# A change to a kernel

A Trainium2 kernel in raw Bass for eight cores. Each change is traced through the code before it is run; then its result is given, and at the end why.

## The inputs

From the reference program:

~~~python
D_MODEL = 1024
BATCH = 1
SEQ = 512
DEPTH = 1
NORM_EPS = 1e-6
RW_HEADS = 8
RW_HEAD_DIM = 64
RW_WIDTH = RW_HEADS * RW_HEAD_DIM
DECAY_LORA = 64
AAA_LORA = 64
GATE_LORA = 160
RW_GN_EPS = 64e-5
RW_SHIFT_WIDTH = 3 * RW_WIDTH + DECAY_LORA + AAA_LORA + GATE_LORA
MLA_HEADS = 8
QK_NOPE = 64
QK_ROPE = 32
V_DIM = 64
Q_LORA = 384
KV_LORA = 256
ROPE_BASE = 10000.0
Q_BLOCK = 128
ATTN_SCALE = 1.0 / math.sqrt(QK_NOPE + QK_ROPE)
IN_WIDTH = RW_SHIFT_WIDTH + Q_LORA + KV_LORA + QK_ROPE + 2 * D_MODEL
PEER_HEADS = 8
N_KEYS = 128
N_EXPERTS = N_KEYS * N_KEYS
PEER_TOPK = 16
D_QUERY = 256
TOKEN_BLOCK = 128
kernel_name = "hybrid_rwkv7_mla_peer_block"
~~~

The reference program's inputs, by name, type and shape, before any split over the cores:

~~~text
x: float32 [1, 512, 1024]
positions: int32 [1, 512]
norm1_w: float32 [1024]
w_in: float32 [1024, 4544]
rw_mu: float32 [1824]
rw_w0: float32 [512]
rw_w2: float32 [64, 512]
rw_a0: float32 [512]
rw_a2: float32 [64, 512]
rw_g2: float32 [160, 512]
rw_k_k: float32 [512]
rw_k_a: float32 [512]
rw_r_k: float32 [8, 64]
rw_ln_w: float32 [512]
rw_ln_b: float32 [512]
rw_w_o: float32 [512, 1024]
mla_q_norm_w: float32 [384]
mla_w_uq: float32 [384, 768]
mla_kv_norm_w: float32 [256]
mla_w_ukv: float32 [256, 1024]
mla_qn_nope_w: float32 [64]
mla_qn_pe_w: float32 [32]
mla_kn_nope_w: float32 [64]
mla_kn_pe_w: float32 [32]
mla_w_o: float32 [512, 1024]
w_out: float32 [1024, 1024]
norm2_w: float32 [1024]
peer_w_query: float32 [1024, 2048]
peer_sub_keys: float32 [8, 2, 128, 128]
peer_u: float32 [16384, 1024]
peer_v: float32 [16384, 1024]
~~~

## The kernel

This version passes the check below. Parts that the changes do not touch are left out, as marked.

~~~python
from contextlib import ExitStack
import numpy as np
import concourse.bass as bass
from concourse import mybir
F32 = mybir.dt.float32
F16 = mybir.dt.float16
I32 = mybir.dt.int32
U32 = mybir.dt.uint32
ALU = mybir.AluOpType
ACT = mybir.ActivationFunctionType
AX = mybir.AxisListType
NCORES = 8
P = 128
T = 512
# ... lines 15 to 18 left out
RT = RW // P
C = 64
NCH = T // C
NPR = NCH * RT
HALF = [slice(0, 64), slice(64, 128)]
GN_EPS = 64e-5
Q_LORA, KV_LORA, ROPE = 384, 256, 32
# ... lines 26 to 35 left out
OWN = slice(T - C, T)
# ... lines 37 to 51 left out
def constant_array():
# ... lines 53 to 61 left out
    half = ROPE // 2
# ... lines 63 to 82 left out
    def link(ins):
        n[0] += 1
        ins.then_inc(sem, 1)
        eng.wait_ge(sem, n[0])
    return link
def diagonal(bd, e):
    return bd[HALF[e], :, HALF[e]]
# ... lines 90 to 93 left out
def phase_trunk(nc, k, io):
    ps, own, small = k.ps, OWN, k.small
    fold, ident, ones, head_ones = map(k.const, ("fold_twice", "ident", "ones", "head_ones"))
    fold = fold[:, 0:C]
    head_of = head_ones[:, ::C]
    rope = slice(0, ROPE)
# ... lines 100 to 109 left out
    w2a2, narrow_w = k.view(26, [RW]), {"kpe": k.view(28, [KT, ROPE]), "gd1": k.view(31, [KT, ROPE])}
    raw_own, diff_own, sg, rk = k.view(30, [2, C + 2]), k.view(30 + 132 / 256, [C]), k.view(25, [2, C]), k.view(24, [RT, C])
    kp_own, keep = k.bonus, small[:, 96:100]
    key, v, kvd, kpe, qd = k.key, k.v, k.kvd, k.kpe, k.qd
# ... lines 114 to 117 left out
    bt, kt = k.view(162.25, [NPR, C]), k.view(178.25, [NPR, C])
    GR = 4
    GP = NPR // GR
    AakT, Kt = ([k.view(base + 2 * s, [GP, C]) for s in range(2)] for base in (64, 80))
    Vt = [k.view(88, [GP, C]), k.view(38, [GP, C])]
    ArkT, ArbT, Vt_last = k.view(20, [RT, C]), k.view(24, [RT, C]), k.view(50, [RT, C])
    KV, Bt, RV = k.view(90, [NPR, C]), k.view(114, [NPR, C]), k.view(130, [NPR, C])
    AabT, A_level = k.view(98, [NPR, C]), [k.view(kb, [NPR, C]) for kb in (8, 40, 106, 122, 154.25)]
    Tm, TmT, X = k.view(0, [NPR, C]), k.view(186.25, [NPR, C]), [k.view(138 + 2 * s, [GP, C]) for s in range(2)]
    ST, W, R, SA, tmp = *(k.view(52 + n, [RT, C]) for n in range(4)), k.view(44, [RT, C])
    K, V = k.view(162.25, [PAIRS, T]), k.view(170.25, [TT, HEADS * NOPE])
    down_sq, k_sq = k.view(122, [KVT, T]), [k.view(26, [T]), k.view(194.25, [T])]
    w_ukv, w_uqn, w_uqp = k.view(72, [KVT, 2 * HEADS * NOPE]), k.view(80, [QT, HEADS * NOPE]), k.view(86, [QT, HEADS * ROPE])
    qn, qn_sq, qn_sd, q_bd, qpe = (k.view(64 + kb, shape) for kb, shape in ((0, [PAIRS, C]), (1, [PAIRS, C]), (2, [PAIRS, C]), (3, [PAIRS, P]), (5, [HEADS, C])))
    q_down_sq, q_down_rstd = k.view(128, [QT, C]), k.view(25.5, [C])
    qpe_sq, qpe_sd, turned = (k.view(kb, [HEADS, C]) for kb in (142, 88, 48))
    kpe_sq, kpe_turned = k.view(126, [T]), k.view(48, [T])
    probs, probsT, diag = k.view(138, [2, T]), k.view(142, [2, TT, P]), k.view(45, [2, P])
    mask, oT = k.view(40, [T]), k.view(51, [RT, C])
    mx, nb, rs, ri = (small[:, 80 + 4 * n:84 + 4 * n] for n in range(4))
    y_state, y, dev, dev_sq, yn, yg = (k.view(kb, [RT, C]) for kb in (53, 44, 54, 46, 47, 36))
    y_sum, y_mean, y_var, y_sd, y_rstd = (small[:, 100 + 4 * n:104 + 4 * n] for n in range(5))
    gates, mla_part, rwkv_part, mixed, mixedT = k.view(32, [2, T]), k.view(38, [T]), k.view(138, [T]), k.view(140, [T]), k.view(142, [RT, P])
    xo = k.view(16, [KT, C])
    w_gate = [k.view(kb, [2 * D]) for kb in (56, 178.25, 98, 8, 72, 80, 106, 122)]
# ... lines 143 to 146 left out
    tile_dst = {"wa": wa, "kpe": kpe, "gd0": sg[:, 0], "gd1": sg[:, 1]}
# ... lines 148 to 151 left out
    for j in range(KVT):
        tile_dst[f"kv{j}"] = kvd[:, j]
# ... lines 154 to 169 left out
    def level_mask(name, rows, n):
        m = k.const(name)[rows]
        return m.unsqueeze(1).to_broadcast([m.shape[0], n, C])
    def group(x, g):
        return x[:, g * GP:(g + 1) * GP]
    def bank(n, rows=slice(0, P), cols=GP * C):
        return ps[rows, n, 0:cols].rearrange("p (n t) -> p n t", t=C)
# ... lines 177 to 183 stand in the diff
    with nc.Block() as block:
        S = lambda names: map(k.sem, names.split())
        x_ld, w_ld, gate_ld, w_out_ld = ([k.sem(f"{name}{s}") for s in range(n)] for name, n in (
            ("x_ld", KT // 2), ("w_ld", NRAW), ("gate_ld", KT), ("w_out_ld", KT // 2)))
        small_ld, lora_ld, ukv_ld, up_ld, mask_ld, w_b_ld, w_a_ld = S(
# ... lines 189 to 201 left out
        kK_done, V_done, bB_done, RV_done, KV_done, own_pairs_done = S(
            "kK_done V_done bB_done RV_done KV_done own_pairs_done")
        ak_out, K_out, Vt_out, ab_out, B_out, RV_out, KV_out, ark_out = S(
            "ak_out K_out Vt_out ab_out B_out RV_out KV_out ark_out")
        level_ready, t_out, tt_out, x_done, x_out, t_done, vlast_out = S(
            "level_ready t_out tt_out x_done x_out t_done vlast_out")
# ... lines 208 to 213 left out
        mla_pe, MLA_PE = k.sem("mla_pe"), in_order("down_sums kv_columns kpe_columns kpe_swap q_up qpe_up q_sums qpe_sums qpe_swap")
        mla_act, MLA_ACT = k.sem("mla_act"), in_order("kvd_squares qd_squares kpe_squares kvd_sd kpe_sd qd_sd q_out qpe_out k_sd q_sd qpe_sd")
        mla_dve, MLA_DVE = k.sem("mla_dve"), in_order("down_inverse kvd0 kvd1 qd0 qd1 qd2 kpe_normed kpe k_inverse q qpe_normed qpe")
# ... lines 217 to 220 left out
        def _(sp):
# ... lines 222 to 225 left out
            sp.dma_start(pos[rope], io["positions"].to_broadcast([ROPE, T])).then_inc(small_ld, 16)
            for n, name in enumerate(streamed):
# ... lines 228 to 230 left out
                if n == NRAW - 1:
                    sp.dma_start(w2a2[0:64], io["rw_w2"]).then_inc(lora_ld, 16)
                    sp.dma_start(w2a2[64:128], io["rw_a2"]).then_inc(lora_ld, 16)
                    sp.dma_start(narrow_w["kpe"], io["w_kpe"]).then_inc(lora_ld, 16)
# ... lines 235 to 243 left out
            sp.wait_ge(KV_done, GR)
            sp.dma_start(w_uqn, io["w_uq_nope"]).then_inc(up_ld, 16)
            sp.wait_ge(RV_done, GR)
# ... lines 247 to 256 left out
            sp.wait_ge(mla_pe, MLA_PE["qpe_up"])
# ... lines 258 to 260 left out
            for b in range(2):
                sp.dma_start(k.norm2_rows[HALF[b]], io["norm2_rows"][b:b + 1].to_broadcast([C, T])).then_inc(mask_ld, 16)
# ... lines 263 to 278 left out
            def query_load(l):
                for half in range(2):
                    sp.dma_start(k.w_q[l][half], io["w_q"][l, half]).then_inc(k.w_q_ld[l], 16)
# ... lines 282 to 295 left out
        def _(pe):
            def project(n):
# ... lines 298 to 302 left out
                for f in range(KT):
# ... lines 304 to 306 left out
                    for w, xs in ((w_hi, x_hi), (w_hi, x_lo), (w_lo, x_hi)):
                        last = pe.matmul(ps[0:m, 1 + n % NB, 0:cols.stop - cols.start], w[:, n % NPART, f, 0:m], xs[:, f, cols],
                                         start=f == 0 and w is w_hi and xs is x_hi, stop=f == KT - 1 and w is w_lo)
                last.then_inc(tile_done, 1)
            def columns_of(rows_, out):
                return pe.matmul(out, rows_.to_broadcast([P, out.shape[0]]), ident, start=True, stop=True)
# ... lines 313 to 318 left out
            for t in range(TT):
                last = columns_of(small[:, t:t + 1], ps[:, 7, t * P:(t + 1) * P])
            last.then_inc(rstd_done, 1)
            def down_sums():
                pe.wait_ge(mla_act, MLA_ACT["kpe_squares"])
# ... lines 324 to 327 left out
                for t in range(TT):
                    pe.matmul(ps[:, 7, TT + t:TT + t + 1], kpe_sq[rope, t * P:(t + 1) * P], ones[rope, 0:1], start=True, stop=True)
                for f in range(QT):
                    last = pe.matmul(ps[:, 7, C:2 * C], ones, q_down_sq[:, f], start=f == 0, stop=f == QT - 1)
                last.then_inc(mla_pe, 1)
# ... lines 333 to 349 stand in the diff
                    pe.wait_ge(lora_ld, 96)
                    pe.wait_ge(tw_ready, 1)
                    for j in range(RT):
                        pe.matmul(ps[:, 4 + j], w2a2[0:64, j * P:(j + 1) * P], wa[0:64], start=True, stop=True).then_inc(z_done, 1)
                if name == "k2":
# ... lines 355 to 364 left out
                if name == "r3":
                    pe.wait_ge(inv_ready, 1)
                    for j in range(RT):
                        for t in range(TT):
                            at_ = 8 + (t * RT + j) * 2
                            for e in range(2):
                                last = columns_of(small[:, at_ + e:at_ + e + 1], ps[HALF[e], 4 + j, t * P:(t + 1) * P])
# ... lines 372 to 379 left out
            pe.wait_ge(rk_ready, RT)
            pe.wait_ge(out_ready, NT - 1)
            pe.matmul(ps[:, 2, 0:RT * C], head_ones, rk.rearrange("p j t -> p (j t)"), start=True, stop=True).then_inc(rk_done, 1)
            def products(bank_, stationary, moving, n, s_at, m_at):
                for q in range(n):
# ... lines 385 to 390 stand in the diff
            pe.wait_ge(at_ready, RT)
            pe.wait_ge(kt_ready, 1)
            pe.wait_ge(rt_own_ready, 1)
            pe.wait_ge(bt_ready, 1)
            products(5, kt, k.rt, RT, LAST * RT, 0).then_inc(own_pairs_done, 1)
            products(6, bt, k.rt, RT, LAST * RT, 0).then_inc(own_pairs_done, 1)
            down_sums()
            pe.wait_ge(g_out, 1)
            pe.wait_ge(out_ready, NT)
            for g in range(GR):
# ... lines 401 to 422 stand in the diff
                if g:
# ... lines 424 to 434 stand in the diff
                    pe.wait_ge(V_done, GR)
                    pe.wait_ge(Vt_out, GR)
                    pe.wait_ge(RV_out, GR)
                if j >= 2:
                    pe.wait_ge(k_out, j - 1)
                for f in range(KVT):
                    last = pe.matmul(ps[:, 4 + j % 2], w_ukv[:, f, j * P:(j + 1) * P], kvd[:, f], start=f == 0, stop=f == KVT - 1)
# ... lines 442 to 449 left out
            def q_up():
# ... lines 451 to 455 left out
                last.then_inc(mla_pe, 1)
            def qpe_up():
                pe.wait_ge(k_out, PAIRS - 1)
                for h in range(HEADS):
                    for f in range(QT):
                        last = pe.matmul(ps[rope, 4, h * C:(h + 1) * C], w_uqp[:, f, h * ROPE:(h + 1) * ROPE], qd[:, f], start=f == 0, stop=f == QT - 1)
                last.then_inc(mla_pe, 1)
            def q_sums():
                pe.wait_ge(mla_act, MLA_ACT["q_out"])
                pe.matmul(ps[:, 7, 0:RT * C], head_ones, qn_sq.rearrange("p j t -> p (j t)"), start=True, stop=True).then_inc(mla_pe, 1)
                pe.wait_ge(mla_act, MLA_ACT["qpe_out"])
                pe.wait_ge(k_out, PAIRS)
                pe.matmul(ps[rope, 5], k.const("pe_ones")[rope], qpe_sq[rope].rearrange("p h t -> p (h t)"), start=True, stop=True).then_inc(mla_pe, 1)
            def k_columns(j):
                if j == 0:
                    pe.wait_ge(mla_dve, MLA_DVE["k_inverse"])
                    pe.wait_ge(mla_act, MLA_ACT["qpe_out"])
                if j >= 2:
                    pe.wait_ge(k_ready, j - 1)
                for t in range(TT):
                    at_ = 48 + (j * TT + t) * 2
                    for e in range(2):
                        last = columns_of(small[:, at_ + e:at_ + e + 1], ps[HALF[e], 4 + 2 * (j % 2), t * P:(t + 1) * P])
                last.then_inc(k_inv_done, 1)
            def qpe_swap():
                pe.wait_ge(mla_dve, MLA_DVE["qpe_normed"])
                pe.wait_ge(mla_act, MLA_ACT["qpe_sd"])
                pe.matmul(ps[rope, 7], k.const("rope_swap")[rope], qpe[rope].rearrange("p h t -> p (h t)"), start=True, stop=True).then_inc(mla_pe, 1)
            def v_tile(t):
                if t == 0:
                    pe.wait_ge(ukv_ld, 16)
                    pe.wait_ge(mla_dve, MLA_DVE["qd2"])
                    pe.wait_ge(KV_out, GR)
                elif t == 1:
                    pe.wait_ge(mla_dve, MLA_DVE["kpe"])
                else:
                    pe.wait_ge(v_out, t - 1)
                for f in range(KVT):
                    last = pe.matmul(ps[:, 6 + t % 2], kvd[:, f, t * P:(t + 1) * P], w_ukv[:, f, HEADS * NOPE:], start=f == 0, stop=f == KVT - 1)
# ... lines 495 to 512 left out
            def first_product(n):
# ... lines 514 to 521 left out
                products(n % 2, A_level[level], Tm, GP, g * GP, g * GP).then_inc(x_done, 1)
            def second_product(m):
                g = m % GR
                pe.wait_ge(x_out, m + 1)
                pe.wait_ge(tt_out, m + 1)
                if m >= NX + 2:
                    pe.wait_ge(tt_out, GR + m - 1)
                elif m >= 2:
                    pe.wait_ge(t_out, GR + m - 1)
# ... lines 531 to 536 stand in the diff
                    last = products(2 + m % 2, X[m % 2], TmT, GP, 0, g * GP)
                last.then_inc(t_done, 1)
            for n in range(NX + GR + LAG):
                if n < NX + GR:
                    first_product(n)
# ... lines 542 to 544 left out
            def gate_piece(n):
                f, side = divmod(n, 2)
# ... lines 547 to 550 left out
                if n == 1:
                    pe.wait_ge(mla_dve, MLA_DVE["qpe"])
                for b in range(2):
                    at_ = side * D + b * T
                    last = pe.matmul(ps[HALF[b], 6 + side], xo[:, f], w_gate[f][:, at_:at_ + T], start=f == 0, stop=f == KT - 1)
                last.then_inc(gate_done, 1)
            def scores(j):
                if j == 0:
                    pe.wait_ge(mla_dve, MLA_DVE["q"])
                    pe.wait_ge(k_ready, PAIRS)
                    pe.wait_ge(mla_dve, MLA_DVE["kpe"])
                    pe.wait_ge(mla_dve, MLA_DVE["qpe"])
# ... lines 563 to 565 left out
                pe.matmul(ps[:, 4], qpe[rope, 2 * j:2 * j + 2].rearrange("p h t -> p (h t)"), kpe[rope], start=False, stop=True).then_inc(s_scored, 1)
# ... lines 567 to 587 left out
            for c in range(NCH):
# ... lines 589 to 591 left out
                if c:
                    pe.wait_ge(s_out, c)
                    products(0, at, ST, RT, c * RT, 0).then_inc(r_done, 1)
                    gate_piece(next(pieces))
                    pe.wait_ge(r_out, c)
                products(1, TmT, R if c else RV, RT, c * RT, 0).then_inc(sa_done, 1)
# ... lines 598 to 601 left out
                if c < LAST:
# ... lines 603 to 605 left out
                    products(2, Bt, SA, RT, c * RT, 0).then_inc(s_done, 1)
# ... lines 607 to 612 left out
            pe.wait_ge(vlast_out, 1)
# ... lines 614 to 620 left out
            products(2, ArbT, SA, RT, 0, 0).then_inc(tail_pe, 1)
# ... lines 622 to 638 left out
            for half, bank_ in ((0, 5), (1, 0)):
                pe.wait_ge(tail_dve, TAIL_DVE[f"mixed{half}"])
# ... lines 641 to 658 left out
        def _(act):
            def split_hi(n):
# ... lines 661 to 670 left out
                act.activation(w_hi[:, n % NPART, :, 0:tile_m(name)], tile_raw(name), ACT.Copy, scale=SCALE).then_inc(w_hi_ready, 1)
# ... lines 672 to 678 left out
            act.activation(small[:, 4:8], ps[:, 0, 0:TT], ACT.Sqrt, scale=1.0 / D, bias=k.eps[:, 0:1]).then_inc(rt_ready, 1)
            for n in range(1, NPART - 1):
                split_hi(n)
            for n in range(KT):
                act.wait_ge(xn_ready, n + 1)
                act.activation(x_hi[:, n], xn[:, n], ACT.Copy).then_inc(hi_ready, 1)
            def beside(name):
# ... lines 686 to 688 left out
                if name == "k1":
                    act.wait_ge(lo_ready, KT // 2)
                    act.wait_ge(lo_pool_ready, KT // 2)
                    for j in range(RT):
                        act.wait_ge(z_done, j + 1)
                        act.activation(lw[:, j], ps[:, 4 + j], ACT.Sigmoid, bias=k.vec("rw_w0", j)).then_inc(sw_ready, 1)
                if name == "k2":
                    for j in range(RT):
                        act.wait_ge(za_done, j + 1)
                        act.activation(a[:, j], ps[:, 4 + j], ACT.Sigmoid, bias=k.vec("rw_a0", j)).then_inc(a_ready, 1)
# ... lines 699 to 701 left out
                if name == "k3":
                    act.wait_ge(mix_done, S_AT["k3"] + 1)
                    for j in range(RT):
                        act.activation(kk2[:, j], key[:, j], ACT.Square, scale=k.vec("rw_k_k", j)).then_inc(kk2_ready, 1)
# ... lines 706 to 712 left out
                if name == "r2":
                    act.activation(ex[:, :], ex[:, :], ACT.Exp).then_inc(ex_ready, 1)
                    act.wait_ge(ss_ready, 1)
                    act.activation(small[:, 8:40], small[:, 8:40], ACT.Sqrt).then_inc(norm_ready, 1)
                if name == "r1":
                    act.wait_ge(g_done, 1)
                    act.activation(k.g[:, :, :], own_view(0), ACT.Copy).then_inc(g_out, 1)
                if name == "v1":
                    act.wait_ge(kt_ready, 1)
                    act.wait_ge(bt_ready, 1)
                    act.activation(down_sq[:, :], kvd[:, :], ACT.Square).then_inc(mla_act, 1)
                if name == "q2":
                    act.wait_ge(out_ready, T_AT["q2"] + 1)
                    act.activation(q_down_sq[:, :], qd[:, :], ACT.Square).then_inc(mla_act, 1)
                    act.activation(kpe_sq[rope], kpe[rope], ACT.Square).then_inc(mla_act, 1)
                if name == "r3":
                    act.wait_ge(ang_ready, 2)
                    for table in (k.sin, k.cos):
                        act.activation(table[rope], table[rope], ACT.Sin).then_inc(rope_ready, 1)
            for n, name in enumerate(TILES):
# ... lines 733 to 737 left out
                if name not in shifted:
                    act.activation(tile_dst[name][0:m], out[:, 1:C + 1] if is_own(name) else out, ACT.Copy, scale=1 / SCALE).then_inc(out_ready, 1)
                elif is_own(name):
                    act.activation(raw_own[0:m, raw_slot[name], 0:C + 1], out[:, 0:C + 1], ACT.Copy, scale=1 / SCALE).then_inc(out_ready, 1)
                else:
                    act.activation(raw[raw_slot[name]][:, 1:T + 1], out, ACT.Copy, scale=1 / SCALE).then_inc(out_ready, 1)
                beside(name)
            act.wait_ge(mla_pe, MLA_PE["down_sums"])
            act.activation(small[:, 40:44], ps[:, 7, 0:TT], ACT.Sqrt, scale=1.0 / KV_LORA, bias=k.eps[:, 0:1]).then_inc(mla_act, 1)
            act.activation(small[:, 44:48], ps[:, 7, TT:2 * TT], ACT.Sqrt, scale=1.0 / ROPE, bias=k.eps[:, 0:1]).then_inc(mla_act, 1)
            act.activation(q_down_rstd, ps[:, 7, C:2 * C], ACT.Sqrt, scale=1.0 / Q_LORA, bias=k.eps[:, 0:1]).then_inc(mla_act, 1)
            for g in range(GR):
# ... lines 750 to 756 stand in the diff
                        act.wait_ge(KV_done, g - 1)
                    if first_bank and g == 0:
                        act.wait_ge(decay_ready, 1)
                        act.wait_ge(rt_own_ready, 1)
                    for half in (1, 0):
                        if half == 0:
# ... lines 763 to 771 stand in the diff
                    act.activation(V[:, t], ps[:, 6 + t % 2], ACT.Copy).then_inc(v_out, 1)
                if n in (2, 3, 5, 6):
                    j = (2, 3, 5, 6).index(n)
                    act.wait_ge(k_done, j + 1)
                    if j >= 2:
                        act.wait_ge(k_ss_done, j - 1)
                    act.activation(K[:, j], ps[:, 4 + j % 2], ACT.Copy)
                    act.activation(k_sq[j % 2], ps[:, 4 + j % 2], ACT.Square).then_inc(k_out, 1)
                if n == 7:
                    act.wait_ge(mla_pe, MLA_PE["q_up"])
                    act.activation(qn_sq[:, :], own_view(7), ACT.Square)
                    act.activation(qn[:, :], own_view(7), ACT.Copy).then_inc(mla_act, 1)
                if n == 8:
                    act.wait_ge(mla_pe, MLA_PE["qpe_up"])
                    heads = ps[rope, 4].rearrange("p (h t) -> p h t", t=C)
                    act.activation(qpe_sq[rope], heads, ACT.Square)
                    act.activation(qpe[rope], heads, ACT.Copy).then_inc(mla_act, 1)
                if n == 9:
                    act.wait_ge(k_ss_done, PAIRS)
                    act.activation(small[:, 48:80], ps[:, 6, 0:2 * TT * PAIRS], ACT.Sqrt, scale=1.0 / NOPE, bias=k.eps[:, 0:1]).then_inc(mla_act, 1)
                if n == 11:
                    act.wait_ge(mla_pe, MLA_PE["q_sums"])
                    act.activation(qn_sd[:, :], own_view(7), ACT.Sqrt, scale=1.0 / NOPE, bias=k.eps[:, 0:1]).then_inc(mla_act, 1)
                    act.wait_ge(mla_pe, MLA_PE["qpe_sums"])
                    act.activation(qpe_sd[rope], ps[rope, 5].rearrange("p (h t) -> p h t", t=C), ACT.Sqrt, bias=k.eps[rope, 0:1]).then_inc(mla_act, 1)
            for n in range(NX + GR + LAG):
                if n < NX + GR:
# ... lines 799 to 801 left out
                    act.activation(X[n % 2], bank(n % 2), ACT.Copy).then_inc(x_out, 1)
# ... lines 803 to 809 left out
            def turned_out(j):
# ... lines 811 to 813 left out
                act.activation(probsT[:, j % 2], ps[:, 5].rearrange("p (t c) -> p t c", c=P), ACT.Copy).then_inc(pt_out, 1)
            def heads_out(j):
                act.wait_ge(o_done, j + 1)
                act.activation(oT[:, j], ps[:, 3, 0:C], ACT.Copy).then_inc(o_out, 1)
            act.wait_ge(v_done, TT)
            act.activation(small[:, 126:127], k.eps[:, 0:1], ACT.Exp)
# ... lines 820 to 829 left out
            act.activation(y_state[:, :], own_view(5), ACT.Copy).then_inc(tail_act, 1)
# ... lines 831 to 835 left out
            act.activation(mixedT[:, 2:4], ps[:, 0, 0:2 * P].rearrange("p (i c) -> p i c", c=P), ACT.Copy).then_inc(tail_act, 1)
        @block.vector
        def _(dve):
# ... lines 839 to 859 left out
            dve.reciprocal(small[:, 0:4], small[:, 4:8]).then_inc(rinv_ready, 1)
# ... lines 861 to 863 left out
            for n in range(KT):
                dve.scalar_tensor_tensor(xn[:, n], x[:, n], k.vec("norm1_w", n), ps[:, 7], ALU.mult, ALU.mult).then_inc(xn_ready, 1)
# ... lines 866 to 870 left out
            def beside(name):
# ... lines 872 to 880 left out
                if name == "k3":
# ... lines 882 to 884 left out
                    for j in range(RT):
                        dve.tensor_scalar(a_mod[:, j], a[:, j], k.vec("rw_k_a", j), keep[:, j:j + 1], ALU.mult, ALU.add).then_inc(am_ready, 1)
                if name == "r2":
# ... lines 888 to 890 left out
                    dve.tensor_scalar(small[:, 8:40], ps[:, 4, 0:2 * TT * RT], 1e-24, None, ALU.max).then_inc(ss_ready, 1)
                    dve.wait_ge(norm_ready, 1)
                    dve.reciprocal(small[:, 8:40], small[:, 8:40]).then_inc(inv_ready, 1)
                if name == "r3":
                    dve.wait_ge(ex_in, 1)
                    for j in range(RT):
                        dve.wait_ge(inv_done, j + 1)
                        dve.scalar_tensor_tensor(kk[:, j], key[:, j], k.vec("rw_k_k", j), ps[:, 4 + j], ALU.mult, ALU.mult).then_inc(kk_ready, 1)
# ... lines 899 to 905 left out
                if name == "v1":
                    dve.wait_ge(an_ready, 1)
                    dve.tensor_tensor(by_unit(bt), by_chunk(kk), by_chunk(a_neg), ALU.mult).then_inc(bt_ready, 1)
# ... lines 909 to 911 left out
                if name == "q0":
                    dve.wait_ge(kp_ready, 1)
                    dve.wait_ge(mix_done, S_AT["r3"] + 1)
                    for j in range(RT):
                        dve.scalar_tensor_tensor(rk[:, j], k.r[:, j], k.vec("rw_r_k", j), kp_own[:, j], ALU.mult, ALU.mult).then_inc(rk_ready, 1)
                    dve.tensor_tensor(k.rt[:, :, :], k.r[:, :, :], ea[:, :, own], ALU.mult).then_inc(rt_own_ready, 1)
            def token_shift(name):
                m, s, n = tile_m(name), raw_slot[name], C if is_own(name) else T
                side = raw_own[0:m, s] if is_own(name) else raw[s]
# ... lines 921 to 924 left out
                dve.tensor_tensor(by, side[:, 0:n], side[:, 1:n + 1], ALU.subtract).then_inc(diff_ready, 1)
                dve.wait_ge(diff_ready, S_AT[name] + 1)
                dve.scalar_tensor_tensor(tile_dst[name][0:m], by, k.vec(*tile_mu[name])[0:m], side[:, 1:n + 1], ALU.mult, ALU.add).then_inc(mix_done, 1)
# ... lines 928 to 936 left out
            for n, dst in enumerate((ArkT, ArbT)):
                dve.wait_ge(own_pairs_done, n + 1)
                dve.tensor_tensor(dst, bank(5 + n, cols=RT * C), level_mask("upto", slice(0, P), RT), ALU.mult).then_inc(ark_out, 1)
            dve.wait_ge(mla_act, MLA_ACT["kpe_sd"])
            dve.reciprocal(small[:, 40:48], small[:, 40:48]).then_inc(mla_dve, 1)
            for g in range(GR):
                dve.wait_ge(kK_done, g + 1)
                if g >= 2:
                    dve.wait_ge(RV_done, g - 1)
                for half in range(2):
                    if half:
                        dve.wait_ge(K_out, 2 * g + 1)
                    dve.tensor_tensor(half_group(AakT[g % 2], 0, half), unit_part(0, half, 1), level_mask("strict", slice(0, P), GP // 2), ALU.mult).then_inc(ak_out, 1)
                dve.wait_ge(bB_done, g + 1)
                for half in range(2):
                    if half:
                        dve.wait_ge(B_out, 2 * g + 1)
                    dve.tensor_tensor(half_group(AabT, g, half), unit_part(2, half, 1), level_mask("strict", slice(0, P), GP // 2), ALU.mult).then_inc(ab_out, 1)
                dve.wait_ge(ab_out, 2 * g + 2)
                link(dve.tensor_tensor(group(TmT, g), group(AabT, g), level_mask("level1_t", slice(0, P), GP), ALU.mult))
                dve.tensor_tensor(group(TmT, g), group(TmT, g), fold.unsqueeze(1).to_broadcast([P, GP, C]), ALU.add).then_inc(tt_out, 1)
# ... lines 958 to 979 stand in the diff
                if n == 9:
                    dve.wait_ge(mla_act, MLA_ACT["k_sd"])
                    dve.reciprocal(small[:, 48:80], small[:, 48:80]).then_inc(mla_dve, 1)
                if n in (12, 13, 15, 16):
                    j = (12, 13, 15, 16).index(n)
                    dve.wait_ge(k_inv_done, j + 1)
                    dve.scalar_tensor_tensor(K[:, j], K[:, j], k.vec("kn_nope_w"), ps[:, 4 + 2 * (j % 2)], ALU.mult, ALU.mult).then_inc(k_ready, 1)
                if n == 11:
                    dve.wait_ge(mla_act, MLA_ACT["q_sd"])
                    link(dve.reciprocal(qn_sd[:, :], qn_sd[:, :]))
                    dve.wait_ge(q_zero, 1)
                    for e in range(2):
                        last = dve.scalar_tensor_tensor(diagonal(q_bd, e), qn[HALF[e]], k.vec("qn_nope_w")[HALF[e]], qn_sd[HALF[e]], ALU.mult, ALU.mult)
                    last.then_inc(mla_dve, 1)
                if n in (14, 17):
                    own_heads = slice((n - 14) // 3 * HEADS // 2, ((n - 14) // 3 + 1) * HEADS // 2)
                    dve.wait_ge(mla_act, MLA_ACT["qpe_sd"])
                    link(dve.reciprocal(qpe_sd[rope, own_heads], qpe_sd[rope, own_heads]))
                if n == 17:
                    dve.scalar_tensor_tensor(qpe[rope], qpe[rope], k.vec("qn_pe_w")[rope], qpe_sd[rope], ALU.mult, ALU.mult).then_inc(mla_dve, 1)
                if n == 20:
                    own_of = lambda table: table[rope, own].unsqueeze(1).to_broadcast([ROPE, HEADS, C])
                    dve.wait_ge(mla_pe, MLA_PE["qpe_swap"])
                    link(dve.tensor_tensor(turned[rope], ps[rope, 7].rearrange("p (h t) -> p h t", t=C), own_of(k.sin), ALU.mult))
                    link(dve.tensor_tensor(qpe[rope], qpe[rope], own_of(k.cos), ALU.mult))
                    dve.tensor_tensor(qpe[rope], qpe[rope], turned[rope], ALU.add).then_inc(mla_dve, 1)
            for n in range(NX + GR + LAG):
# ... lines 1007 to 1010 left out
                if 0 <= m < NX:
                    dve.tensor_tensor(group(Tm, g), bank(2 + m % 2), group(Tm, g), ALU.add).then_inc(t_out, 1)
                    dve.wait_ge(t_out, GR + m + 1)
                    dve.transpose(group(TmT, g).rearrange("p n t -> p (n t)"), group(Tm, g).rearrange("p n t -> p (n t)")).then_inc(tt_out, 1)
                if m >= NX:
                    dve.tensor_tensor(group(TmT, g), bank(2 + m % 2), group(TmT, g), ALU.add).then_inc(tt_out, 1)
# ... lines 1017 to 1024 left out
            def bottom(j):
# ... lines 1026 to 1029 left out
                dve.tensor_scalar(diag[:, j % 2], ident, ri[:, j:j + 1], None, ALU.mult).then_inc(diag_ready, 1)
            for c in range(NCH):
                now = slice(c * RT, (c + 1) * RT)
                if c:
                    dve.wait_ge(r_done, c)
                    dve.tensor_tensor(R, bank(0, cols=RT * C), RV[:, now], ALU.add).then_inc(r_out, 1)
# ... lines 1036 to 1040 left out
                dve.tensor_copy(SA, bank(1, cols=RT * C)).then_inc(sa_out, 1)
# ... lines 1042 to 1050 left out
                if c < LAST - 1:
                    dve.wait_ge(s_out, c + 1)
                    dve.tensor_tensor(W, ST, KV[:, (c + 1) * RT:(c + 2) * RT], ALU.add).then_inc(w_add, 1)
# ... lines 1054 to 1095 left out
        def _(pool):
# ... lines 1097 to 1104 left out
            for t, (table, quarter) in enumerate(((k.sin, 0.0), (k.cos, 0.25))):
# ... lines 1106 to 1115 left out
                pool.tensor_scalar(table[rope], table[rope], float(np.float32(3.1415925)), -float(np.float32(3.1415925)), ALU.min, ALU.max).then_inc(ang_ready, 1)
# ... lines 1117 to 1129 left out
            pool.tensor_tensor(by_unit(kt), by_chunk(key), by_chunk(k_neg), ALU.mult).then_inc(kt_ready, 1)
# ... lines 1131 to 1133 left out
            pool.wait_ge(mla_pe, MLA_PE["down_sums"])
            for g in range(GR):
                pool.wait_ge(ab_out, 2 * g + 2)
                for level, dst in zip(LEVELS[1:], A_level):
                    pool.tensor_tensor(group(dst, g), group(AabT, g), level_mask(f"level{level}_t", slice(0, P), GP), ALU.mult).then_inc(level_ready, 1)
            pool.wait_ge(RV_done, GR)
            pool.memset(q_bd[:, :], 0.0).then_inc(q_zero, 1)
            pool.wait_ge(q_zero, 1)
def phase_peer(nc, k, io):
# ... lines 1143 to 1159 left out
    ps = k.ps
    fold = k.const("fold_twice")[:, 0:C]
    iota = k.const("iota").unsqueeze(1).to_broadcast([P, TOPK, TOPK])
    with nc.Block() as block:
# ... lines 1164 to 1177 left out
        def _(pe):
            ident, fold_twice = k.const("ident"), k.const("fold_twice")
# ... lines 1180 to 1198 left out
            def scores(l):
# ... lines 1200 to 1202 left out
                for i in range(4):
                    half, side = divmod(i, 2)
                    last = pe.matmul(ps[HALF[half], 3 + l % 2, side * NK:(side + 1) * NK], qT[:, l % 2, i], k.subk[:, 4 * l + i], start=True, stop=True)
                last.then_inc(sc_done, 1)
            for half, bank in ((0, 0), (1, 4)):
                pe.wait_ge(hw_ready, half + 1)
# ... lines 1209 to 1242 left out
        def _(act):
# ... lines 1244 to 1247 left out
            act.activation(hwT[:, 2:4], ps[:, 4, 0:2 * P].rearrange("p (i c) -> p i c", c=P), ACT.Copy).then_inc(hT_out[1], 1)
            act.wait_ge(rstd_ready, 1)
            act.activation(hn, hw, ACT.Copy, scale=rstd).then_inc(hn_ready, 1)
# ... lines 1251 to 1376 left out
def laid_out(inputs):
    get = lambda n: np.asarray(inputs[n])
    half = ROPE // 2
# ... lines 1380 to 1401 left out
    for group, start, tiles in (("r", 0, RT), ("k", RW, RT), ("v", 2 * RW, RT), ("q", q_at, QT), ("kv", kv_at, KVT)):
# ... lines 1403 to 1427 left out
def build(nc, io):
    with ExitStack() as ctx:
# ... lines 1430 to 1433 left out
        k.small = ctx.enter_context(nc.sbuf_tensor("small", [P, P], F32))
        k.eps = ctx.enter_context(nc.sbuf_tensor("eps", [P, 2], F32))
        k.chunk_decay = ctx.enter_context(nc.sbuf_tensor("chunk_decay", [P, RT, NCH], F32))
        k.ps = ctx.enter_context(nc.psum_tensor("ps", [P, 8, 512], F32))
        def view(at_kb, shape, dtype=F32):
            words = int(np.prod(shape)) * mybir.dt.size(dtype) // 4
            at = int(at_kb * 256)
            a = arena[:, at:at + words]
            if dtype != F32:
                a = a.bitcast(dtype)
            if len(shape) > 1:
                names = "abcd"[:len(shape)]
                a = a.rearrange(f"p ({' '.join(names)}) -> p {' '.join(names)}", **dict(zip(names[1:], shape[1:])))
            return a
        k.view = view
# ... lines 1449 to 1452 left out
        k.kvd, k.kpe, k.key, k.v = view(32, [KVT, T]), view(36, [T]), view(40, [RT, T]), view(48, [RT, T])
        k.sin, k.cos = view(196.25, [T]), view(198.25, [T])
# ... lines 1455 to 1462 left out
        k.vec = lambda name, n=0: k.vecs[:, VEC_AT[name] + n:VEC_AT[name] + n + 1]
        k.const = lambda name: k.consts[:, CONST_AT[name][0]:sum(CONST_AT[name])]
# ... lines 1465 to 1485 left out
~~~

## The check

Each version is built for the chip and then run in the instruction-level simulator with its race detector on. The run must end, and the outputs must be finite and agree with the reference within bounds. A version can fail by a data race, a semaphore race, a deadlock, NaN or inf, wrong values, a read of memory that it has not written, or a refusal by the build. The simulator fills memory that was never written with NaN and refuses most reads of bytes that still belong to an earlier tile. The race detector takes semaphore waits and drains, with what follows from them, as order. Queue order serves between TensorE's matmuls and transposes, except in the row-tile case below; on another engine it does not order a compute instruction's write after an earlier compute instruction's read, whatever the distance. It also counts as data races, when nothing orders them, two engines on one PSUM bank and 32-partition quadrant, reads included; two matmuls from different row tiles of one tiling mode into one bank and quadrant; and two Pool instructions in which different Q7 cores both read or both write the same 16 partitions, the cores being counted from each operand's start partition. A wait on an engine's compute instruction covers its earlier compute instructions. Most reads of SBUF or PSUM bytes last written under another tensor's name are refused, padding included.

## Change 1, to the kernel above

~~~diff
--- before.py
+++ after.py
@@ -177,7 +177,13 @@
     def unit_part(first_bank, half, part_):
         return ps[:, first_bank + half].rearrange("p (n x t) -> p n x t", x=2, t=C)[:, :, part_]
     def half_group(x, g, half):
-        return x[:, g * GP + half * (GP // 2):g * GP + (half + 1) * (GP // 2)]
+        return x[:, g * GP + half:(g + 1) * GP:2]
+    def two_banks(n):
+        return ps[:, n:n + 2, 0:GP // 2 * C].rearrange("p b (i t) -> p b i t", t=C)
+    def by_parity(x):
+        return x.rearrange("p (i b) t -> p b i t", b=2)
+    def crossed(q, e):
+        return (q + e) % 2
     def own_view(n, at_=0):
         return ps[:, n, at_:at_ + RT * C].rearrange("p (j t) -> p j t", t=C)
     NX, LAG = (len(LEVELS) - 2) * GR, 2
@@ -333,17 +339,17 @@
             def kv_columns():
                 pe.wait_ge(mla_dve, MLA_DVE["down_inverse"])
                 for t in range(TT):
-                    last = columns_of(small[:, 40 + t:41 + t], ps[:, 7, t * P:(t + 1) * P])
+                    last = columns_of(small[:, 40 + t:41 + t], ps[:, 2, t * P:(t + 1) * P])
                 last.then_inc(mla_pe, 1)
             def kpe_columns():
                 pe.wait_ge(mla_dve, MLA_DVE["kvd1"])
                 for t in range(TT):
-                    last = columns_of(small[:, 44 + t:45 + t], ps[rope, 7, t * P:(t + 1) * P])
+                    last = columns_of(small[:, 44 + t:45 + t], ps[rope, 2, t * P:(t + 1) * P])
                 last.then_inc(mla_pe, 1)
             def kpe_swap():
                 pe.wait_ge(mla_dve, MLA_DVE["kpe_normed"])
                 pe.wait_ge(mla_act, MLA_ACT["qd_sd"])
-                pe.matmul(ps[rope, 7], k.const("rope_swap")[rope], kpe[rope], start=True, stop=True).then_inc(mla_pe, 1)
+                pe.matmul(ps[rope, 2], k.const("rope_swap")[rope], kpe[rope], start=True, stop=True).then_inc(mla_pe, 1)
             for n, name in enumerate(TILES):
                 project(n)
                 if name == "k1":
@@ -385,6 +391,12 @@
                     for e in range(2):
                         last = pe.matmul(ps[HALF[e], bank_, q * C:(q + 1) * C], stationary[HALF[e], s_at + q], moving[HALF[e], m_at + q], start=True, stop=True)
                 return last
+            def crossed_products(bank_, stationary, moving):
+                for q in range(GP):
+                    for e in range(2):
+                        o = crossed(q, e)
+                        last = pe.matmul(ps[HALF[e], bank_ + q % 2, q // 2 * C:(q // 2 + 1) * C], stationary[HALF[o], q], moving[HALF[o], q], start=True, stop=True)
+                return last
             def fold_and(n):
                 fold_word, step = int(FOLD_KB * 256), int((AT_KB - FOLD_KB) * 256) + n * C
                 return k.arena[:, fold_word:fold_word + 2 * step].rearrange("p (s x) -> p s x", s=2)[:, :, 0:C]
@@ -401,22 +413,26 @@
                 for side, first_bank, done_ in ((kt, 0, kK_done), (None, 4, V_done), (bt, 2, bB_done)):
                     if side is None:
                         if g:
-                            pe.wait_ge(Vt_out, g)
+                            pe.wait_ge(KV_out, g)
                         else:
                             pe.wait_ge(mix_done, len(shifted))
+                            pe.wait_ge(mla_act, MLA_ACT["qd_sd"])
                         for q in range(GP):
                             chunk, j = divmod(g * GP + q, RT)
                             for e in range(2):
-                                last = pe.matmul(ps[HALF[e], 4, q * C:(q + 1) * C], v[HALF[e], j, chunk * C:(chunk + 1) * C], ident[HALF[e], HALF[e]], start=True, stop=True)
+                                last = pe.matmul(ps[HALF[crossed(q, e)], 6 + q % 2, q // 2 * C:(q // 2 + 1) * C], v[HALF[e], j, chunk * C:(chunk + 1) * C], ident[HALF[e], HALF[e]], start=True, stop=True)
                     else:
                         if g:
                             pe.wait_ge(ak_out if side is kt else ab_out, 2 * g)
                             pe.wait_ge(K_out if side is kt else B_out, 2 * g)
+                            if side is bt:
+                                pe.wait_ge(mla_dve, MLA_DVE[("kvd1", "kpe_normed", "kpe_normed")[g - 1]])
                         elif side is bt:
                             pe.wait_ge(ark_out, 1)
                         for q in range(GP):
                             for e in range(2):
-                                last = pe.matmul(ps[HALF[e], first_bank + q // 4, q % 4 * P:(q % 4 + 1) * P], side[HALF[e], g * GP + q], fold_and(g * GP + q)[HALF[e]], start=True, stop=True)
+                                o = crossed(q, e) if side is kt else e
+                                last = pe.matmul(ps[HALF[o], first_bank + q % 2, q // 2 * P:(q // 2 + 1) * P], side[HALF[e], g * GP + q], fold_and(g * GP + q)[HALF[e]], start=True, stop=True)
                     last.then_inc(done_, 1)
                 pe.wait_ge(ak_out, 2 * g + 2)
                 pe.wait_ge(Vt_out, g + 1)
@@ -424,11 +440,11 @@
                     pe.wait_ge(RV_out, g)
                 else:
                     pe.wait_ge(ark_out, 2)
-                products(5, AakT[g % 2], Vt[g % 2], GP, 0, 0).then_inc(RV_done, 1)
+                crossed_products(4, AakT[g % 2], Vt[g % 2]).then_inc(RV_done, 1)
                 pe.wait_ge(K_out, 2 * g + 2)
-                if g:
-                    pe.wait_ge(KV_out, g)
-                products(6, Kt[g % 2], Vt[g % 2], GP, 0, 0).then_inc(KV_done, 1)
+                crossed_products(6, Kt[g % 2], Vt[g % 2]).then_inc(KV_done, 1)
+                pe.wait_ge(ab_out, 2 * g + 2)
+                pe.wait_ge(B_out, 2 * g + 2)
                 (kv_columns, kpe_columns, kpe_swap, lambda: None)[g]()
             def k_pair(j):
                 if j == 0:
@@ -531,6 +547,7 @@
                 else:
                     pe.wait_ge(ab_out, 2 * GR)
                     pe.wait_ge(B_out, 2 * GR)
+                    pe.wait_ge(mla_dve, MLA_DVE["kpe"])
                 if m < NX:
                     last = products(2 + m % 2, TmT, X[m % 2], GP, g * GP, 0)
                 else:
@@ -750,7 +767,7 @@
                 act.wait_ge(V_done, g + 1)
                 if g >= 2:
                     act.wait_ge(KV_done, g - 1)
-                act.activation(Vt[g % 2], bank(4), ACT.Copy).then_inc(Vt_out, 1)
+                act.activation(by_parity(Vt[g % 2]), two_banks(6), ACT.Copy).then_inc(Vt_out, 1)
                 for first_bank, dst, at_, done_, theirs, ours in ((0, Kt[g % 2], 0, kK_done, ak_out, K_out), (2, Bt, g, bB_done, ab_out, B_out)):
                     act.wait_ge(done_, g + 1)
                     if first_bank == 0 and g >= 2:
@@ -763,9 +780,11 @@
                             act.wait_ge(theirs, 2 * g + 1)
                         act.activation(half_group(dst, at_, half), unit_part(first_bank, half, 0), ACT.Copy).then_inc(ours, 1)
                 act.wait_ge(KV_done, g + 1)
-                act.activation(group(KV, g), bank(6), ACT.Copy).then_inc(KV_out, 1)
+                act.activation(by_parity(group(KV, g)), two_banks(6), ACT.Copy).then_inc(KV_out, 1)
                 if g == GR - 1:
-                    act.activation(Vt_last[:, :], Vt[g % 2][:, GP - RT:], ACT.Copy).then_inc(vlast_out, 1)
+                    act.activation(Vt_last[:, ::2], Vt[g % 2][:, GP - RT::2], ACT.Copy)
+                    act.activation(Vt_last[HALF[0], 1::2], Vt[g % 2][HALF[1], GP - RT + 1::2], ACT.Copy)
+                    act.activation(Vt_last[HALF[1], 1::2], Vt[g % 2][HALF[0], GP - RT + 1::2], ACT.Copy).then_inc(vlast_out, 1)
             def beside_inverse(n):
                 for t in {1: (0, 1), 3: (2,), 4: (3,)}.get(n, ()):
                     act.wait_ge(v_done, t + 1)
@@ -958,22 +977,22 @@
                 dve.wait_ge(tt_out, g + 1)
                 dve.transpose(group(Tm, g).rearrange("p n t -> p (n t)"), group(TmT, g).rearrange("p n t -> p (n t)")).then_inc(t_out, 1)
                 dve.wait_ge(RV_done, g + 1)
-                dve.tensor_copy(group(RV, g), bank(5)).then_inc(RV_out, 1)
+                dve.tensor_copy(by_parity(group(RV, g)), two_banks(4)).then_inc(RV_out, 1)
                 if g == 0:
                     dve.wait_ge(mla_act, MLA_ACT["qd_sd"])
                     link(dve.reciprocal(q_down_rstd, q_down_rstd))
                     dve.wait_ge(mla_pe, MLA_PE["kv_columns"])
                     for f in range(KVT):
-                        dve.scalar_tensor_tensor(kvd[:, f], kvd[:, f], k.vec("mla_kv_norm_w", f), ps[:, 7], ALU.mult, ALU.mult).then_inc(mla_dve, 1)
+                        dve.scalar_tensor_tensor(kvd[:, f], kvd[:, f], k.vec("mla_kv_norm_w", f), ps[:, 2], ALU.mult, ALU.mult).then_inc(mla_dve, 1)
                     for f in range(QT):
                         dve.scalar_tensor_tensor(qd[:, f], qd[:, f], k.vec("mla_q_norm_w", f), q_down_rstd, ALU.mult, ALU.mult).then_inc(mla_dve, 1)
                 if g == 1:
                     dve.wait_ge(mla_pe, MLA_PE["kpe_columns"])
-                    dve.scalar_tensor_tensor(kpe[rope], kpe[rope], k.vec("kn_pe_w")[rope], ps[rope, 7], ALU.mult, ALU.mult).then_inc(mla_dve, 1)
+                    dve.scalar_tensor_tensor(kpe[rope], kpe[rope], k.vec("kn_pe_w")[rope], ps[rope, 2], ALU.mult, ALU.mult).then_inc(mla_dve, 1)
                 if g == GR - 1:
                     dve.wait_ge(mla_pe, MLA_PE["kpe_swap"])
                     dve.wait_ge(rope_ready, 2)
-                    link(dve.tensor_tensor(kpe_turned[rope], ps[rope, 7], k.sin[rope], ALU.mult))
+                    link(dve.tensor_tensor(kpe_turned[rope], ps[rope, 2], k.sin[rope], ALU.mult))
                     link(dve.tensor_tensor(kpe[rope], kpe[rope], k.cos[rope], ALU.mult))
                     dve.tensor_tensor(kpe[rope], kpe[rope], kpe_turned[rope], ALU.add).then_inc(mla_dve, 1)
             def beside_inverse(n):
~~~

### Trace

1. The diff, hunk by hunk.
 - Helpers: `half_group` becomes a stride-2 pick. `two_banks`, `by_parity`, `crossed` are new.
 - `kv_columns`, `kpe_columns`, `kpe_swap`: output moves from bank 7 to bank 2.
 - `crossed_products` is new.
 - V transposes: bank 4 to banks 6/7, waits become `KV_out` g or `qd_sd`. The kt side writes crossed halves, q spread by parity over two banks. The bt side gains an `mla_dve` wait.
 - RV: bank 5 to 4/5. KV: bank 6 to 6/7, its `KV_out` wait dropped. `ab_out` and `B_out` waits are added before the column work.
 - `second_product`: a wait on `kpe`.
 - ACT: `Vt` and `KV` copies read two banks; `Vt_last` becomes three copies.
 - DVE: the RV copy reads banks 4/5; kvd, kpe and turned kpe read bank 2.

2. Shapes. NPR = 8·4 = 32, GR = 4, GP = 8. `half_group(x, g, 1)` is columns g·8+1, 3, 5, 7: four units. `unit_part` gives n = 4 from one bank. q goes to bank q%2, slot q//2 of 128 columns, so unit q = 2i+half matches. `two_banks` takes 4·64 = 256 columns from two banks, [P, 2, 4, 64]; `by_parity` gives [P, 2, 4, 64] with unit 2i+b. These agree. Each reader has one PSUM tensor input, and the outputs are in SBUF.

3. Do crossed halves compute the right thing? For q odd, V of half e lands at half 1-e, and the K product of half e also lands at half 1-e. `crossed_products` for output e uses o = 1-e on both operands, which hold data of half e. The output returns to half e. For q even nothing crosses. The values hold.

4. Row tiles. V, q = 1: rows 0-63 go to bank 7, partitions 64-127; rows 64-127 go to partitions 0-63. q = 0 uses bank 6 straight. Each bank and half takes one row tile. KV at q odd writes half e from rows of 1-e, the same pairing. Bank 1 turns straight again in the inverse, but the g = 3 trip has waited `ak_out` 8 and `K_out` 8. Bank 5 was straight in `own_pairs`; RV at g = 0 waits `ark_out` 2. These close.

5. `Vt_last`: Vt[g%2] units 4..7 at g = 3 are chunk 7. Units 5 and 7 are crossed, and the two half copies swap them back to j = 1, 3. Only the last increments; ACT is strict FIFO and a wait on its instruction covers its earlier ones.

6. Bank 6 at g = 0. The writer before it is `products(6, bt, k.rt, RT, LAST * RT, 0)`; its reader is DVE, `dve.tensor_tensor(dst, bank(5 + n, ...))` with n = 1, which raises `ark_out` to 2. Does PE wait for that before writing V into bank 6? The new sequence at g = 0 is: kt into banks 0/1 with no wait; then `mix_done`, `qd_sd`, and the V transposes into 6/7. `ark_out` 1 is waited at bt, and `ark_out` 2 before RV, both later in PE's order. Through `qd_sd`: ACT issues it after `down_sums`, with no printed wait on DVE between. `mix_done` counts token shifts, and the `ark_out` instructions raise no part of it. The middle lines of `down_sums` are left out, so a wait there cannot be excluded. On the printed lines DVE's read of bank 6 and PE's write at q = 0 are unordered. The old code wrote V to bank 4 and touched bank 6 only after `ark_out` 2.

7. Other reuse of 6/7. V at g = 1 waits `KV_out` 1, which is ACT's read. KV at g overwrites V after `Vt_out` g+1. `down_sums` in bank 7 is read by ACT up to `qd_sd`, which PE now waits. Closed, apart from step 6.

8. Banks 4/5. RV at g = 1 waits `RV_out` 1, DVE's copy of both banks. Closed.

9. Bank 2 across the trips.
 - g = 0: after `ab_out` 2 and `B_out` 2, `kv_columns` writes bank 2. DVE reads it for kvd0 and kvd1. bt at g = 1 waits `kvd1`. Closed.
 - g = 1: after `ab_out` 4 and `B_out` 4, `kpe_columns`. DVE reads at g = 1 and raises `kpe_normed`. bt at g = 2 waits it. Closed.
 - g = 2: `kpe_swap` writes `ps[rope, 2]`. bt at g = 3 waits index 2 of `("kvd1", "kpe_normed", "kpe_normed")`, again `kpe_normed`, which was reached before the swap. The bt matmuls of q = 0, 2, 4, 6 then fill all 512 columns of bank 2.

10. When is the swap read? DVE reads it under `if g == GR - 1`, after `dve.wait_ge(RV_done, g + 1)`, that is RV_done 4. PE issues RV of g = 3 after bt of g = 3, and the Trainium skill (PSUM page) states that matmuls complete in program order. So `kpe_turned` takes B products in place of the rotated key, on every schedule. The added `kpe` wait in `second_product` comes after all this.

11. Is that same read ordered with ACT? ACT reads bank 2 as half 0 of B at g = 3 and raises `B_out` to 8, after `ab_out` 7 and `bB_done` 4. DVE's half 1 waits only `B_out` 7, which is bank 3. RV_done 4 follows `ak_out` 8, `Vt_out` 4 and `RV_out` 3; PE's wait on `B_out` 8 stands after RV and KV. `rope_ready` is older. So ACT's read of bank 2 and DVE's read of `ps[rope, 2]`, in quadrant 0, have no order. The PSUM page of the Trainium skill counts two readers on one bank and quadrant as a collision, and the check does too. This pair rests on printed lines only.

12. Could a deadlock come earlier? At g = 0 PE waits `ab_out` 2 and `B_out` 2. DVE's ab half 1 needs `B_out` 1, given by ACT's half 1; ACT's half 0 needs `ab_out` 1. These move on. bt at g = 2 waits `kpe_normed`, which DVE gives after RV_done 2 and `kpe_columns` of g = 1, both earlier on PE. No cycle.

13. Weighing. Bank 6 at g = 0 lacks an order on the printed lines, and bank 2 at g = 3 lacks one between ACT and DVE. The lost swap would also give wrong finite values, but these are seen only when outputs are compared, while the detector meets the unordered accesses during the run. The forecast is a data race, with wrong values behind it.

Verdict before the run: it fails with a data race (chance of passing: 3 in 100).

### Result

The version failed with a data race.

~~~text
PsumBankConflict: PSUM bank conflict (core 0): PE WRITE(ps) and the earlier DVE READ(ps) both use PSUM bank 6, partitions 0-31, and nothing orders them: the earlier instruction is DVE instruction #110 and engine PE is only synchronized with DVE instructions through #107.
Prior Instruction I-3182 : DVE TensorTensor wait:S[trunk_own_pairs_done]>=2 out=[dt.float32@arena_set+6144:[[51328, 128], [1, 256]]] in=[dt.float32@ps_set+3072:[[4096, 128], [1, 256]], dt.float32@consts_set+1040:[[1616, 128], [0, 4], [1, 64]]] op=AluOpType.mult  update:S[trunk_ark_out]++1
Current Instruction I-878 :  PE Matmult wait:S[trunk_mla_act]>=6 out=[dt.float32@ps_set+3072:[[4096, 64], [1, 64]]] in=[dt.float32@consts_set+256:[[1616, 64], [1, 64]], dt.float32@arena_set+12288:[[51328, 64], [1, 64]]] start_tensor_calc=True stop_tensor_calc=True tile_size=(64, 64) tile_position=(0, 0) 
~~~

## Trying a fix

Step 6 found this fault: PE's I-878 is the first V transpose, in bank 6, and DVE's I-3182 is the read that raises `ark_out` to 2; the wait on `qd_sd` (6) does not follow it. PE must wait for 2 first. Steps 10 and 11 need `kpe_swap` after the last B copy.

~~~diff
--- before.py
+++ after.py
@@ -418,4 +418,5 @@
                             pe.wait_ge(mix_done, len(shifted))
                             pe.wait_ge(mla_act, MLA_ACT["qd_sd"])
+                            pe.wait_ge(ark_out, 2)
                         for q in range(GP):
                             chunk, j = divmod(g * GP + q, RT)
@@ -446,5 +447,5 @@
                 pe.wait_ge(ab_out, 2 * g + 2)
                 pe.wait_ge(B_out, 2 * g + 2)
-                (kv_columns, kpe_columns, kpe_swap, lambda: None)[g]()
+                (kv_columns, kpe_columns, lambda: None, kpe_swap)[g]()
             def k_pair(j):
                 if j == 0:
~~~

`ark_out` 2 needs only products already issued, so the new wait should not block. The swap at g = 3 follows `ab_out` 8 and `B_out` 8; DVE reads it after `kpe_swap`, and `second_product` waits for `kpe` before bank 2 is written again. The counts of `mla_pe` keep their order, and `kpe_turned` still follows the last reads of `v`. The risk left is an unprinted wait or an unprinted bank user; passing is likely. Chance of passing: 85 in 100.

The patched version passed the check.

The run confirms that both hunks together pass, though neither was tested alone; no chip ran it. The `ark_out` 2 wait cures the reported fault, and the moved swap cures steps 10 and 11. "Steps 10 and 11 need `kpe_swap` after the last B copy" is too strong: reading the swap before bt of g = 3 would also do, with scratch clear of `v`. The swap is now issued in the g = 3 trip and no longer in the g = 2 trip. The later `ark_out` 2 wait before RV is now redundant.

## Why change 1 failed

The deciding rule is the check's: two engines on one PSUM bank and quadrant need an order. In the passing kernel V went to bank 4, and bank 6 was first rewritten by KV, after the `ark_out` 2 wait that stands before RV. The PSUM page of the Trainium skill measures the same collision as a hardware error with wrong read data, and an early transpose could also overwrite the products. So the results can be wrong on a chip as well; this version was not run on one.

The trace in hindsight. The forecast was right. Step 6 decided it and names the reported pair. It left open a wait in the unprinted lines of `down_sums`; the result shows that nothing there orders the read. Steps 9 to 11 named a second fault in bank 2, which no run shows, since the patch mended both at once. The patched version issues the swap in the g = 3 trip, after the waits for `ab_out` 8 and `B_out` 8, so no B product follows it before DVE's read. Moving DVE's rotation to g = 2 instead would need another place for `kpe_turned`, or a wait for the V transposes of g = 3 before it is written: at 48 it overlaps `v`, which those transposes still read.

To carry over. When a product moves to another PSUM bank, find that bank's last user, reader or writer, on every other engine, for the first trip as well as the later ones, and check that a wait covering it stands before the moved write, not merely later in the same trip. For a value parked in a bank across trips, check that its reader comes before the next write over it, and that the reader is ordered against every other engine's use of that bank and quadrant, reads included.
